# A change to a kernel

A Trainium2 kernel in raw Bass. Each change is traced through the code before it is run; then its result is given, and at the end why.

## The inputs

From the reference program:

~~~python
D_MODEL = 1024
BATCH = 1
SEQ = 1024
DEPTH = 1
DEC_BATCH = 8
DEC_SEQ = 1
PAST_LEN = 256
PAGE_SIZE = 128
N_HEADS = 8
HEAD_DIM = 64
V_DIM = 2 * HEAD_DIM
QK_WIDTH = N_HEADS * 2 * HEAD_DIM
ATTN_WIDTH = N_HEADS * V_DIM
ROPE_THETA = 10000.0
Q_BLOCK = 128
POOL_WINDOWS = (2, 4, 8, 16)
POOL_GROUPS = len(POOL_WINDOWS)
POOL_GROUP_DIM = 128
POOL_WIDTH = POOL_GROUPS * POOL_GROUP_DIM
POOL_OUT_DIM = D_MODEL // POOL_GROUPS
POOL_BUF = max(POOL_WINDOWS) - 1
N_BRANCHES = 2
IN_COLS = 2 * QK_WIDTH + ATTN_WIDTH + POOL_WIDTH + N_BRANCHES * D_MODEL
N_GROUPS = 4
EXPERTS_PER_GROUP = 4
N_EXPERTS = N_GROUPS * EXPERTS_PER_GROUP
TOP_K_IN_GROUP = 2
EXPERT_FF = D_MODEL // 4
LN_EPS = 1e-5
SUBLN_EPS = 1e-5
N_MOD = 6
kernel_name = "hybrid_pool_diffattn_hmoe_decode_step"
~~~

The reference program's inputs, by name, type and shape:

~~~text
x_prompt: float32 [1, 1024, 1024]
x_sample: float32 [8, 1, 1024]
cache_k: float32 [1, 20, 128, 8, 2, 64]
cache_v: float32 [1, 20, 128, 8, 128]
state_pool: float32 [1, 8, 15, 512]
page_table: int32 [8, 2]
c_prompt: float32 [1, 1024]
c_sample: float32 [8, 1024]
w_ada: float32 [1, 1024, 6144]
b_ada: float32 [1, 6144]
w_in: float32 [1, 1024, 5632]
lambda_q1: float32 [1, 64]
lambda_k1: float32 [1, 64]
lambda_q2: float32 [1, 64]
lambda_k2: float32 [1, 64]
subln_g: float32 [1, 128]
w_pool: float32 [1, 4, 128, 256]
pool_scale: float32 [1, 1024]
w_out: float32 [1, 1024, 1024]
ln1_g: float32 [1, 1024]
ln1_b: float32 [1, 1024]
w_group: float32 [1, 1024, 4]
b_group: float32 [1, 4]
w_router: float32 [1, 1024, 16]
b_router: float32 [1, 16]
w_e_gate: float32 [1, 16, 1024, 256]
w_e_up: float32 [1, 16, 1024, 256]
w_e_down: float32 [1, 16, 256, 1024]
ln2_g: float32 [1, 1024]
ln2_b: float32 [1, 1024]
~~~

## The kernel

This version passes the check below. Parts that the changes do not touch are left out, as marked.

~~~python
from contextlib import ExitStack
import numpy as np
import concourse.bass as bass
from concourse import mybir
F32 = mybir.dt.float32
F32R = mybir.dt.float32r
BF16 = mybir.dt.bfloat16
I32 = mybir.dt.int32
U32 = mybir.dt.uint32
ALU = mybir.AluOpType
ACT = mybir.ActivationFunctionType
AX = mybir.AxisListType
P = 128
D = 1024
KC = D // P
SEQ = 1024
NS = 8
T = SEQ + NS
PIECE = T // 3
NT = SEQ // P
H = 8
# ... lines 22 to 36 left out
SLOT_TILES = (2 * T + NE * (P - 1)) // P
# ... lines 38 to 49 left out
def constants():
# ... lines 51 to 76 left out
    pos = np.concatenate([np.arange(SEQ), np.full(NS, PAST)]).astype(np.float32)
# ... lines 78 to 81 left out
    def __init__(self, sem, per, first=0):
        self.sem, self.per, self.first = sem, per, first
    def wait(self, eng, h, k):
        eng.wait_ge(self.sem, h * self.per + (self.first + k + 1))
# ... lines 86 to 89 left out
        self.sem, self.last = sem, last
    def wait(self, eng, value):
        eng.wait_ge(self.sem, self.last + value)
class Chain:
    def __init__(self, eng, sem):
        self.eng, self.sem, self.base, self.n = eng, sem, 0, 0
# ... lines 96 to 118 left out
def _build(nc, ctx, I, O):
# ... lines 120 to 123 left out
    def dram(name, shape, dt=F32):
        return nc.dram_tensor(name, shape, dt, kind="Internal").ap()
# ... lines 126 to 128 left out
    F = sb("F", [P, NF], F32)
# ... lines 130 to 136 left out
        def take(self, n, *dims):
            a = self.t[:, self.at:self.at + n]
            self.at += n
            assert self.at <= self.size, (self.at, self.size)
            if len(dims) == 2:
                a = a.rearrange("p (a b) -> p a b", a=dims[0])
            if len(dims) == 3:
                a = a.rearrange("p (a b c) -> p a b c", a=dims[0], b=dims[1])
            return a
# ... lines 146 to 149 left out
    S = ctx.enter_context(nc.psum_tensor("S", [P, 2048], F32))
# ... lines 151 to 170 left out
    ks = smp.take(8)
    sE = smp.take(16, 8, 2)
    sT = smp.take(32, 2, 16)
    wsum = smp.take(16, 2, 8)
    dgw = smp.take(8)
    stat = smp.take(12, 2, 6)
    mv = smp.take(2)
    rstd1 = smp.take(1)
# ... lines 179 to 185 stand in the diff
    x_p = I["x_prompt"].rearrange("b s d -> (b s) d")
    x_s = I["x_sample"].rearrange("b s d -> (b s) d")
    w_in = I["w_in"][0].rearrange("(k p) n -> p k n", p=P)
    w_ada = I["w_ada"][0].rearrange("(k p) n -> p k n", p=P)
    y_p = O[0].rearrange("b s d -> (b s) d")
    y_s = O[1].rearrange("b s d -> (b s) d")
    nk_p = O[2].rearrange("l b (t p) h m d -> (l b) p t h (m d)", p=P)
    nv_p = O[3].rearrange("l b (t p) h d -> (l b) p t h d", p=P)
# ... lines 194 to 204 left out
    v_chain, a_chain, p_chain = sem("vector_chain"), sem("scalar_chain"), sem("gpsimd_chain")
    f = Pool_(F, NF)
    cossin = f.take(2 * T, 2, T)
    xr = f.take(9 * D, 9, D)
    crow = f.take(D)
    AW = 256
    modrow = [crow[:, D - AW * (b + 1):D - AW * b] for b in range(3)]
    ada_from = f.at - 3 * AW
    badab = [f.take(AW) for _ in range(3)]
    sTc = f.take(72, 8, 9)
    adaw = [f.take(KC * AW, KC, AW) for _ in range(2)]
    ada_one = f.at - KC * AW
    adaw.append(f.take(KC * AW, KC, AW))
    ada_end = f.at
    f.at = NF - 1344
    h32 = [f.take(512) for _ in range(2)]
    lamv = f.take(256, 4, 64)
    hs32 = f.take(64, 8, 8)
    NADA = NMOD * D // AW
# ... lines 224 to 233 left out
    hT = [r.take(KC * T, KC, T) for _ in range(2)]
    whl = [[r.take(KC * P, KC, P) for _ in range(2)] for _ in range(2)]
# ... lines 236 to 251 left out
    f.take(2 * T)
    ubuf = [f.take(16 + T) for _ in range(2)]
    sA = f.take(16 + SEQ)
    sB = f.take(16 + SEQ)
    pooled = f.take(T)
    poolo = [f.take(T) for _ in range(2)]
# ... lines 258 to 264 left out
    f.at = NF - 128
    upo = f.take(128)
    r1 = Pool_(R, NR)
    r1.at = r_heads + 4 * SEQ
    plr = [r1.take(T) for _ in range(2)]
    wpr = [r1.take(256) for _ in range(2)]
# ... lines 271 to 287 left out
    f.take(2 * T)
    cosT, sinT = cossin[:, 0, :], cossin[:, 1, :]
    Pr = f.take(2 * SEQ, 2, SEQ)
    Wt = f.take(3 * SEQ, 3, SEQ)
    gate0 = [f.take(PIECE) for _ in range(2)]
    gate1 = f.take(T)
    poolc = f.take(T)
    O32 = f.take(T)
    sqr = f.take(T)
    kout = f.take(SEQ, 8, P)
    vt32 = f.take(SEQ, 8, P)
    KV = f.take(16 * P, 16, P)
    q32, k32, v32 = f.take(T), f.take(T), f.take(T)
    assert f.at - 3 * T >= ada_one + KC * AW // 2 - KC * P
    swp = [f.take(PIECE) for _ in range(2)]
    wraw2 = [f.take(KC * P, KC, P) for _ in range(2)]
    wraw = wraw2
    assert f_pool <= f.at - 2 * KC * P and f.at - KC * P <= NF - 1344
# ... lines 306 to 310 left out
    Bd = sqr[:, 0:1024].rearrange("p (b f) -> p b f", b=8)
    r2 = Pool_(R, NR)
    r2.at = r_heads
    qhl = [r2.take(SEQ) for _ in range(2)]
    khl = [r2.take(SEQ) for _ in range(2)]
    vhl = [r2.take(SEQ, 8, P) for _ in range(2)]
    wt = [[r2.take(512, 2, 256) for _ in range(2)] for _ in range(2)]
    def ev(name, per, first=0):
        return Event(sem(name), per, first)
    s_ready, smax, exp_done, comb = ev("s_ready", 8), ev("smax", 8), ev("exp_done", 8), ev("comb", 8)
    t_ready, wt_hi, wt_lo, pv_done = ev("t_ready", 10), ev("wt_hi", 10), ev("wt_lo", 10), ev("pv_done", 10)
# ... lines 322 to 327 left out
    pnT_ready, w8_done, os_ready, os_copied = ev("pnT_ready", 1), ev("w8_done", 1), ev("os_ready", 1), ev("os_copied", 1)
    osT_ready, osT_copied = ev("osT_ready", 1), ev("osT_copied", 1)
    sq_done, ms_ready, ln_done, rst_done = ev("sq_done", 1), ev("ms_ready", 3), ev("ln_done", 3), ev("rst_done", 1)
    gate0_used = ev("gate0_used", 3)
    merged = ev("merged", 1)
    k_landed, v_landed = sem("kpages_landed"), sem("vpages_landed")
    poolc_landed = sem("poolc_landed")
    mg_st = sem("merged_stored")
# ... lines 336 to 342 stand in the diff
    g1b, l1g, l1b, sc2b, sh2b = at(7872), at(18160), at(16096), at(19192), at(20216)
    h2t = [at(8904), at(9936)]
    h2T = at(10968).rearrange("p (k n) -> p k n", k=KC)
    sc2s, g1s, sh2s = at(14048), at(15072), at(12000)
    wo32 = [at(a) for a in (18160, 19192, 20216, 12000, 13024)]
    f = Pool_(F, NF)
    f.at = 21240
    wrgv = f.take(KC * 20, KC, 20)
    brg = f.take(20)
    rlv = f.take(180, 9, 20)
    assert f.at <= NF - 18 * SLOT_TILES - P
# ... lines 354 to 360 stand in the diff
    def at3(n):
        t = NT if n == 0 else n - 1
        return t, NS if n == 0 else P
    wo_landed = [Again(ld_ada[i], 32 * ABUF.count(i)) for i in range(3)] + [Again(swap_landed[i], 64 * 3 * H) for i in range(2)]
    x3_landed, X3 = pool_st, 16 * 4
    off3_done, norm3_done = Again(comb.sem, 8 * H), Again(wt_hi.sem, 10 * H)
    mb_hi, mb_lo = Again(v_hi.sem, H), Again(bd_done.sem, H)
    wo_hi, wo_lo = sem("wo_hi"), sem("wo_lo")
    tab_landed = sem("tab_landed")
    m_landed = [Again(sem(f"m_landed{i}"), 0) for i in range(2)] + [Again(state_st, 16)]
    m_hi, m_lo = sem("m_hi"), sem("m_lo")
    wout_ready, wout_used = sem("wout_ready"), sem("wout_used")
# ... lines 373 to 388 left out
    M1, M2, M12, slotf = [f.take(144, 9, 16) for _ in range(4)]
# ... lines 390 to 397 left out
    oh_g, esel, oh1, oh2 = [f.take(36, 9, 4) for _ in range(4)]
    rt36 = [f.take(36, 9, 4) for _ in range(2)]
    r9 = [f.take(9) for _ in range(4)]
# ... lines 401 to 403 left out
    f.at = NF - 18 * SLOT_TILES - P
    row_ids = f.take(P)
    tile_w = f.take(18 * SLOT_TILES, 18, SLOT_TILES)
    r3.at = KC * 512 * 4 + 2 * D * 2
    row_hot = r3.take(18 * P, 18, P)
    r3.at = KC * 512 * 2
    tile_hot = r3.take(18 * SLOT_TILES, 18, SLOT_TILES)
    tile_tok = r3.take(18 * SLOT_TILES, 18, SLOT_TILES)
# ... lines 412 to 415 left out
    raw_g, raw_u = [[at(a, KC * FF).rearrange("p (k n) -> p k n", k=KC) for a in pair] for pair in ((12000, 0), (14048, 2048))]
    raw_d = [at(a, 2 * D).rearrange("p (k n) -> p k n", k=2) for a in (4096, 6144)]
# ... lines 418 to 421 left out
    assert f_tables + 3 * D <= NF - 18 * SLOT_TILES
    r4 = Pool_(R, NR)
    gu = [[r4.take(KC * 512, KC, 512) for _ in range(2)] for _ in range(2)]
    dn = [[r4.take(2 * D, 2, D) for _ in range(2)] for _ in range(2)]
    hg = [[r4.take(D, KC, P) for _ in range(2)] for _ in range(2)]
    aT = [r4.take(FF, 2, P) for _ in range(2)]
# ... lines 428 to 436 left out
    x5 = [at(a + D * i) for a in (12000, 0) for i in range(4)] + [at(14048)]
    ya = [at(4096 + D * i) for i in range(7)] + [at(20192), at(12000)]
    yb, g2s = [at(16096), at(20192)], at(13024)
    f = Pool_(F, NF)
    f.at = 11264
    total5 = [f.take(1) for _ in range(3)]
    nmean5 = [f.take(1) for _ in range(3)]
    square5 = [f.take(1) for _ in range(3)]
    rstd5 = [f.take(1) for _ in range(3)]
    aident = f.take(P)
    assert f.at <= 12000
    f.at = f_tables
    g2b, l2g, l2b = [f.take(D) for _ in range(3)]
# ... lines 450 to 481 left out
    LAST = 9 + 15 * (H - 1)
# ... lines 483 to 489 left out
    def ready(eng, g):
        eng.wait_ge(piece_ready.sem, 3 * U_CHUNKS + g + 1)
# ... lines 492 to 498 left out
    def _(sp):
        with nc.allow_non_contiguous_dma(reason="small tables by feature"):
# ... lines 501 to 563 left out
            def swap(g):
                h, n = kind(g)
                turn = 6 * h + n
                cols = slice((n % 3) * PIECE, (n % 3 + 1) * PIECE)
                dst, src_rows = swp[turn % 2], (q32, k32)[n // 3][:, cols]
# ... lines 569 to 574 left out
                if kind(g)[1] < 6:
                    swap(g)
                if g % 3 == 2 and g // 3 + 3 < N_CHUNKS:
                    chunk(g // 3 + 3)
            def rows_stored(h):
                kt_copied.wait(sp, h, 1)
                sp.dma_start(nk_p[0, :, :, h:h + 1, :].rearrange("p t a d -> p t (a d)"), kout).then_inc(kout_st, 16)
                kt_copied.wait(sp, h, 4)
                sp.dma_start(nv_p[0, :, :, h:h + 1, :].rearrange("p t a d -> p t (a d)"), vt32).then_inc(vout_st, 16)
# ... lines 584 to 591 stand in the diff
                if k >= 5:
                    sp.wait_ge(wo_lo, k - 4)
# ... lines 594 to 606 stand in the diff
                    sp.wait_ge(var_done, n - 1)
                sp.dma_start(x3[n % 2][0:rows, :], x_p[t * P:t * P + rows, :] if n else x_s).then_inc(x3_landed[n % 2], 16)
            def table(dst, src):
                sp.dma_start(dst, src).then_inc(tab_landed, 16)
            def first_w_out():
                chunk_split(sp, N_CHUNKS - 2)
                chunk_split(sp, N_CHUNKS - 1)
                for k in range(3):
# ... lines 615 to 625 left out
            def first_columns():
                columns3(0)
                columns3(1)
                table(g1b, mod_d[0:1, 2 * D:3 * D].to_broadcast([P, D]))
            def last_tables():
                for k in range(5, 8):
                    w_out_chunk(k)
                gate0_used.wait(sp, H - 1, 2)
                table(l1b, I["ln1_b"].to_broadcast([P, D]))
                os_ready.wait(sp, H - 1, 0)
                table(g1s[0:NS, :], mod_d[1:9, 2 * D:3 * D])
# ... lines 637 to 642 stand in the diff
                    sp.wait_ge(wo_lo, k + 1)
                    table(dst, src.to_broadcast([P, D]))
                table(sh2s[0:NS, :], mod_d[1:9, 3 * D:4 * D])
                t_ready.wait(sp, H - 1, 9)
                rows3(1)
            chunk(2)
            for g in range(9):
                piece_loads(g)
            page_of = [sp.value_load(pt[0:1, n:n + 1], min_val=0, max_val=N_PHYS - 1) for n in range(16)]
            sp.wait_ge(ada_done, NADA)
            pages(0, ck, k_landed)
            for h in range(H):
                for i in range(8):
                    if i == 1:
                        rows_stored(h)
                        if h == H - 1:
                            first_w_out()
                    if i == 4 and h:
# ... lines 661 to 667 stand in the diff
                        sp.dma_start(poolc, pool_d[h]).then_inc(poolc_landed, 16)
                        if h == H - 1:
                            first_columns()
                        sT_done.wait(sp, h, 0)
                        pages(h, cv, v_landed)
                    for g in step_pieces(h, i):
                        piece_loads(g)
                if h < H - 1:
                    os_ready.wait(sp, h, 0)
                    pages(h + 1, ck, k_landed)
# ... lines 678 to 684 stand in the diff
            columns3(6)
            rows3(3)
            columns3(7)
            rows3(4)
            columns3(8)
            sp.wait_ge(h2_done, 1)
            sp.wait_ge(wout_used, 1)
            sp.dma_start(raw_g[0], I["w_e_gate"][0, 0].rearrange("(k p) n -> p k n", p=P)).then_inc(e_landed[0], 16)
# ... lines 693 to 735 left out
            sp.dma_start(g2b, mod_d[0:1, 5 * D:6 * D].to_broadcast([P, D])).then_inc(tab5, 16)
            sp.dma_start(l2g, I["ln2_g"].to_broadcast([P, D])).then_inc(tab5, 16)
            sp.dma_start(l2b, I["ln2_b"].to_broadcast([P, D])).then_inc(tab5, 16)
# ... lines 739 to 756 left out
            for t in range(NT + 1):
                out_ready.wait(sp, t + 1)
                sp.dma_start(y_p[t * P:(t + 1) * P, :] if t < NT else y_s, ya[t][0:P if t < NT else NS, :]).then_inc(out_st.sem, 16)
                if t == 2:
                    sp.dma_start(x5[NT][0:NS, :], x1_d[SEQ:T, :]).then_inc(x5_landed[2].sem, 16)
                    sp.dma_start(g2s[0:NS, :], mod_d[1:9, 5 * D:6 * D]).then_inc(tab5, 16)
            out_st.wait(sp, 16 * (NT + 1))
    @block.tensor
    def _(pe):
        mm, tr = nc.tensor.matmul, nc.tensor.transpose
        def mm3(out, w, m, start=True, stop=True):
            mm(out, w[0], m[1], start=start, stop=False)
            mm(out, w[1], m[0], start=False, stop=False)
            return mm(out, w[0], m[0], start=False, stop=stop)
        pe.wait_ge(ld_c, 48)
        pe.wait_ge(silu_done, 1)
        for k in range(KC):
# ... lines 774 to 776 left out
        def ada(n, bank):
            pe.wait_ge(ld_ada[ABUF[n]], 32 * ada_turn(n))
            for k in range(KC):
                last = mm(bank[0:9, 0:AW], sTc[:, k, :], adaw[ABUF[n]][:, k, :], start=(k == 0), stop=(k == KC - 1))
# ... lines 781 to 807 left out
        def late(n):
# ... lines 809 to 812 left out
            for k in range(KC):
                for j in range(LANES):
                    last = mm(bank[32 * j:32 * j + 9, 0:LW], sTc[:, k, :], adaw[ABUF[n]][:, k, LW * j:LW * j + LW],
                              start=(k == 0), stop=(k == KC - 1), skip_group_check=True)
# ... lines 817 to 820 left out
        for k in range(KC):
# ... lines 822 to 824 left out
        def piece(b, s, bank, low):
            x = [t[:, :, s * PIECE:(s + 1) * PIECE] for t in hT]
            for k in range(KC):
# ... lines 828 to 830 left out
            for k in range(KC):
                last = mm(bank[:, 0:PIECE], whl[b][1][:, k, :], x[0][:, k, :], start=False, stop=(k == KC - 1))
# ... lines 833 to 838 left out
        def turn_u(g):
# ... lines 840 to 842 left out
            tr(UBANK[g][0:BUF, 0:P], ubuf[g % 2][:, 16 + SEQ - BUF:16 + SEQ], ident)
            tr(UBANK[g][0:NS, P:2 * P], ubuf[g % 2][:, 16 + SEQ:16 + T], ident).then_inc(uT_ready, 1)
        def pooling(g):
            pe.wait_ge(pool_split, 2 * (g + 1))
            pe.wait_ge(pl_hi, 2 * (g + 1))
            for c in range(2):
                for s in range(3):
# ... lines 850 to 852 left out
                    mm3(POOLBANK[n % 2][:, 0:PIECE], [w[:, c * P:(c + 1) * P] for w in wpr],
# ... lines 854 to 877 left out
        def kv_rows(h, n):
# ... lines 879 to 888 left out
            else:
                tr(bank[0:NS, 0:P], k32[:, SEQ:T], ident)
                last = tr(bank[0:NS, P:2 * P], v32[:, SEQ:T], ident)
            last.then_inc(kt_ready.sem, 1)
        def scores(h, i):
# ... lines 894 to 903 left out
            for a in range(0, L, 512):
                n = min(512, L - a)
                for x, y in ((0, 1), (1, 0), (0, 0)):
                    for m in range(2):
                        half = slice(HD * m, HD * m + HD)
                        mm(S[:, m * SEQ + a:m * SEQ + a + n], qhl[x][half, i * P:(i + 1) * P], khl[y][half, a:a + n],
                           start=(x == 0 and y == 1), stop=(x == 0 and y == 0), skip_group_check=True)
            for m in range(2):
                last = mm(S[:, m * SEQ + i * P:m * SEQ + L], identb[:, :], maskb[:, :], start=False, stop=True, skip_group_check=True)
            last.then_inc(s_ready.sem, 1)
# ... lines 914 to 935 left out
        def product(h, n):
# ... lines 937 to 944 left out
            for j in range(2):
                last = mm3(OB[:, 0:256], [v[:, 2 * g + j, :] for v in vhl], [w[:, j, :] for w in wt[n % 2]],
                           start=(g == 0 and j == 0), stop=(g == p and j == 1))
            last.then_inc(pv_done.sem, 1)
# ... lines 949 to 954 left out
        def squares(h):
# ... lines 956 to 963 left out
            for c in range(3):
                mm((SQBANK if h < H - 1 else SQLAST)[c][:, 0:PIECE], ones, sqr[:, c * PIECE:(c + 1) * PIECE], start=True, stop=True).then_inc(ms_ready.sem, 1)
# ... lines 966 to 982 left out
            for r in range(4):
                for j in range(4):
                    last = mm(TB[0][32 * j:32 * j + NS, 0:P], W8[:, 4 * r + j, :], KV[:, 4 * r + j, :],
                              start=(r == 0 and j > 0), stop=(r == 3), skip_group_check=True)
            last.then_inc(os_ready.sem, 1)
        def sample_columns(h):
            os_copied.wait(pe, h, 0)
            mm(TB[0][:, 0:NS], os32, const("lane"), start=True, stop=True).then_inc(osT_ready.sem, 1)
# ... lines 991 to 998 stand in the diff
                else:
                    exp_done.wait(pe, H - 1, 7)
                if n == 2 and 0 in halves:
                    ln_done.wait(pe, H - 1, 0)
            if k == KC - 1:
                mb_hi.wait(pe, n + 1)
                mb_lo.wait(pe, n + 1)
            if n == 0:
                pe.wait_ge(wo_hi, k + 1)
                pe.wait_ge(wo_lo, k + 1)
            for q in halves:
                last = mm3(WB[n][0:rows, 512 * q:512 * q + 512], [m[:, k, 0:rows] for m in mhl[n]],
                           [w[:, k, 512 * q:512 * q + 512] for w in wo], start=(k == 0), stop=(k == KC - 1))
            if k == KC - 1:
                last.then_inc(wout_ready, 1)
# ... lines 1014 to 1101 left out
        squares(H - 1)
        for k in range(5, 7):
            unit(1, k)
        for k in range(7):
            unit(2, k, (1,))
        for k in range(7):
            unit(2, k, (0,))
        for n in range(3):
            unit(n, 7)
# ... lines 1111 to 1121 stand in the diff
        def turn_rows3(n, c, bank):
            rows = at3(n)[1]
            if c == 0:
                pe.wait_ge(h2_done, n + 1)
            if bank is T0:
                pe.wait_ge(h2T_copied, 2 * n + c)
            for k in range(4 * c, 4 * c + 4):
                last = tr(bank[:, (k % 4) * P:(k % 4) * P + rows], h2t[n % 2][0:rows, k * P:(k + 1) * P], ident[0:rows, 0:rows])
            last.then_inc(h2T_ready, 1)
        def router(n):
            t, rows = at3(n)
            pe.wait_ge(h2T_copied, 2 * n + 2)
            for k in range(KC):
                last = mm(OB[0:rows, 20 * t:20 * t + 20], h2T[:, k, 0:rows], wrgv[:, k, :], start=(k == 0), stop=(k == KC - 1))
# ... lines 1136 to 1167 left out
        def turn_rows(n, b, landed, later):
# ... lines 1169 to 1171 left out
            for k in range(KC):
# ... lines 1173 to 1176 left out
        def gate_up(n, b, later):
# ... lines 1178 to 1181 left out
            for q in range(2):
# ... lines 1183 to 1185 left out
                for k in range(4 * q, 4 * q + 4):
                    last = mm3(Sb[b], [x[:, k, :] for x in hg[b]], [w[:, k, :] for w in gu[b]], start=(k == 0), stop=(k == KC - 1))
# ... lines 1188 to 1195 left out
        def down(n, b, later):
# ... lines 1197 to 1202 left out
            for q in range(2):
                for c in range(2):
                    last = mm3(Sb[2 + q], [a[:, c, :] for a in aT], [w[:, c, 512 * q:512 * q + 512] for w in dn[b]],
                               start=(c == 0), stop=(c == 1))
            last.then_inc(dn_used, 1)
        def tile4(n, b, landed, before, more=True):
# ... lines 1209 to 1233 left out
        for t in range(NT + 1):
            rows = P if t < NT else NS
            bank = WB[t % 3]
# ... lines 1237 to 1239 left out
            for q in range(2):
                cols = slice(512 * q, 512 * q + 512)
                mm(bank[0:rows, cols], aident[0:rows, 0:rows], x5[t][0:rows, cols], start=True, stop=False)
            mul5.wait(pe, t + 1)
            for q in range(2):
                cols = slice(512 * q, 512 * q + 512)
                last = mm(bank[0:rows, cols], ident[0:rows, 0:rows], ya[t][0:rows, cols], start=False, stop=True)
            last.then_inc(sum5.sem, 1)
    @block.scalar
    def _(act):
# ... lines 1250 to 1253 left out
        def act_(out, in_, func=ACT.Copy, **kw):
            return nc.scalar.activation(out, in_, func, **kw)
# ... lines 1256 to 1263 left out
        act_(hT[0][:, :, SEQ:T], hs32).then_inc(h_hi, 1)
# ... lines 1265 to 1309 left out
        def split(s):
            act.wait_ge(w_landed[s % 2], raw_landed(s))
            if s >= 2:
                ready(act, 3 * (s - 2) + 2)
            act_(whl[s % 2][0], wraw2[s % 2]).then_inc(w_hi.sem, 1)
        def take(g):
            h, n = kind(g)
            cols = slice((n % 3) * PIECE, (n % 3 + 1) * PIECE)
            if n in (0, 3) and h:
                qk_lo.wait(act, h - 1, 0)
            if n in (3, 6) and h:
                kt_ready.wait(act, h - 1, 4)
            if n == 12 and h:
                if h < H - 1:
                    merged.wait(act, h - 1, 0)
                else:
                    kt_ready.wait(act, h, 4)
            ready(act, g)
            bank = PBANK[g % 2][:, 0:PIECE]
            if n < 9:
                act_((q32, k32, v32)[n // 3][:, cols], bank).then_inc(piece_copied.sem, 1)
            elif n < 12:
                turn = 3 * h + n - 9
                if turn == 0:
                    for b in range(2):
                        act.wait_ge(pool_st[b], 16 * 4)
                if h == H - 1:
                    qk_lo.wait(act, h, 0)
                elif turn >= 2:
                    act.wait_ge(gate0_used.sem, turn - 1)
                act_(gate0[turn % 2] if h < H - 1 else q32[:, cols], bank, ACT.Tanh, scale=0.5).then_inc(piece_copied.sem, 1)
            else:
                act_((gate1 if h < H - 1 else k32)[:, cols], bank, ACT.Tanh, scale=0.5).then_inc(piece_copied.sem, 1)
            if g % 3 == 2 and g // 3 + 2 < N_CHUNKS and g != 8:
                split(g // 3 + 2)
# ... lines 1345 to 1361 left out
        def operands_qk(h):
            if h:
                s_ready.wait(act, h - 1, 7)
            piece_rope.wait(act, h, 5)
            act_(qhl[0], q32[:, 0:SEQ], ACT.Copy, scale=SCALE)
            act_(khl[0], k32[:, 0:SEQ]).then_inc(qk_hi.sem, 1)
        def operands_v(h):
            if h:
                pv_done.wait(act, h - 1, 9)
            kt_copied.wait(act, h, 3)
            act_(vhl[0], vt32).then_inc(v_hi.sem, 1)
        def exps(h, i):
# ... lines 1374 to 1378 left out
            act_(Pr[:, 1, 0:L], S[:, SEQ:SEQ + L], ACT.Exp, bias=nmax[:, 1:2], accum_out=esum[:, 1:2]).then_inc(exp_done.sem, 1)
        def weights(h, n):
            t_ready.wait(act, h, n)
            if n >= 2 or h:
                pv_done.wait(act, h, n - 2)
            act_(wt[n % 2][0], TB[0][:, :].rearrange("p (a b) -> p a b", a=2)).then_inc(wt_hi.sem, 1)
        def outputs(h, p):
            pv_done.wait(act, h, (p + 1) * (p + 2) // 2 - 1)
            if p == 0 and h:
                merged.wait(act, h - 1, 0)
            act_(O32[:, 256 * p:256 * p + 256], OB[:, 0:256]).then_inc(o_copied.sem, 1)
        def squares(h):
# ... lines 1391 to 1394 left out
            act_(sqr, O32, ACT.Square).then_inc(sq_done.sem, 1)
        def inverse_rms(h):
            for c in range(3):
                ms_ready.wait(act, h, c)
                act_(sqr[:, c * PIECE:(c + 1) * PIECE], (SQBANK if h < H - 1 else SQLAST)[c][:, 0:PIECE], ACT.Ln, scale=1.0 / P, bias=const("eps")).then_inc(ln_done.sem, 1)
            ln_done.wait(act, h, 2)
            act_(sqr, sqr, ACT.Exp, scale=-0.5).then_inc(rst_done.sem, 1)
# ... lines 1402 to 1406 left out
            for j in range(4):
                last = act_(os32[32 * j:32 * j + NS, :], TB[0][32 * j:32 * j + NS, 0:P])
            last.then_inc(os_copied.sem, 1)
        def sample_columns(h):
            osT_ready.wait(act, h, 0)
            act_(O32[:, SEQ:T], TB[0][:, 0:NS]).then_inc(osT_copied.sem, 1)
        def w_out_hi(k):
            wo_landed[k % 5].wait(act, 16 * (k // 5 + 1))
# ... lines 1415 to 1427 stand in the diff
        late(EARLY)
        late(EARLY + 1)
        w_split(1)
        for g in range(4):
            if 1 <= g < 3:
                w_split(g + 1)
            if g >= 2:
                act.wait_ge(pool_split, 2 * (g - 1))
# ... lines 1436 to 1460 left out
        for h in range(H):
            for i in range(8):
# ... lines 1463 to 1491 left out
                    weights(h, 0)
                    filler()
                    operands_v(h)
                    filler()
                if i == 3:
                    exps(h, i)
                    if h:
                        inverse_rms(h - 1)
# ... lines 1500 to 1505 stand in the diff
                    filler()
                    weights(h, 2)
                    filler()
                    if h == H - 1:
                        w_out_hi(0)
                if i == 5:
                    outputs(h, 1)
                    exps(h, i)
# ... lines 1514 to 1520 stand in the diff
                    weights(h, 3)
                    exps(h, i)
                    filler()
                    weights(h, 4)
                    filler()
# ... lines 1526 to 1532 stand in the diff
                        operands_qk(h + 1)
                    exps(h, i)
                    filler()
                    outputs(h, 2)
                    sample_rows(h)
                    filler()
                    if h == H - 1:
                        w_out_hi(5)
                    sample_columns(h)
        for n in range(6, 10):
            weights(H - 1, n)
            if n < 8:
# ... lines 1545 to 1559 stand in the diff
            act_(rstd1[0:rows, :], mv[0:rows, 1:2], ACT.Sqrt, bias=const("eps")[0:rows, :]).then_inc(std_done, 1)
        def normal(n):
            rows = at3(n)[1]
            off3_done.wait(act, n + 1)
            act_(y3[0:rows, :], y3[0:rows, :], ACT.Identity, scale=rstd1[0:rows, :], bias=off3[0:rows, :]).then_inc(norm3_done.sem, 1)
        def x1_store(n):
            t, rows = at3(n)
            act.wait_ge(x1_ready, n + 1)
            act.dma_start(x1_d[t * P:t * P + rows, :], x1t[n % 2][0:rows, :]).then_inc(x1_st[n % 2], 16)
        def h2_store(n):
            t, rows = at3(n)
            act.wait_ge(h2_done, n + 1)
            act.dma_start(h2_d[t * P:t * P + rows, :], h2t[n % 2][0:rows, :]).then_inc(h2_st[n % 2], 16)
        def columns(n, c, bank):
            rows = at3(n)[1]
            act.wait_ge(h2T_ready, 2 * n + c + 1)
            if n:
# ... lines 1577 to 1610 stand in the diff
        ca(3)
        cb(3)
        deviation(5)
        normal(5)
        h2_store(4)
        x1_store(5)
        ca(4)
        deviation(6)
# ... lines 1619 to 1645 left out
        def gate_up_hi(n, b, landed):
            act.wait_ge(e_landed[b], landed)
            for q in range(2):
                k = slice(4 * q, 4 * q + 4)
# ... lines 1650 to 1678 left out
        def tile4(n, b, i, before, more=True):
# ... lines 1680 to 1691 left out
        act.wait_ge(wout_ready, NT + 1)
# ... lines 1693 to 1707 left out
        def total(t):
            rows = P if t < NT else NS
            sum5.wait(act, t + 1)
            act_(x5[t][0:rows, :], WB[t % 3][0:rows, :], ACT.Identity, accum_out=total5[t % 3][0:rows, :]).then_inc(total_done.sem, 1)
        def squared(t):
            rows = P if t < NT else NS
            mean_done.wait(act, t + 1)
            act_(WB[t % 3][0:rows, :], x5[t][0:rows, :], ACT.Square, bias=nmean5[t % 3][0:rows, :], accum_out=square5[t % 3][0:rows, :]).then_inc(square_done.sem, 1)
            square_done.wait(act, t + 1)
            act_(rstd5[t % 3][0:rows, :], square5[t % 3][0:rows, :], ACT.Sqrt, scale=1.0 / D, bias=const("eps")[0:rows, :]).then_inc(std5.sem, 1)
# ... lines 1718 to 1723 left out
    def _(dve):
        V = Chain(dve, v_chain)
        TT, TS, STT = nc.vector.tensor_tensor, nc.vector.tensor_scalar, nc.vector.scalar_tensor_tensor
# ... lines 1727 to 1770 left out
        V(TT(hT[1][:, :, SEQ:T], hs32, hT[0][:, :, SEQ:T].bitcast(F32), ALU.subtract))
# ... lines 1772 to 1776 left out
        V(TT(neglam, lamt[:, 1:2], lamt[:, 0:1], ALU.subtract))
        V(TS(neglam, neglam, LAM_INIT, None, ALU.subtract))
# ... lines 1779 to 1789 left out
        def pooled_rows(g, win):
# ... lines 1791 to 1793 left out
            for l in range(g + 1):
                w, dst = 1 << l, (sA, sB)[l % 2]
                V(TT(dst[:, 16:16 + SEQ], cur[:, 16:16 + SEQ], cur[:, 16 - w:16 - w + SEQ], ALU.add))
                cur = dst
            V(TT(cur[:, 16:32], cur[:, 16:32], const("corr")[:, 16 * g:16 * g + 16], ALU.mult))
            V(STT(out=pooled[:, 0:SEQ], in0=cur[:, 16:16 + SEQ], scalar=1.0 / win, in1=ub[:, 16:16 + SEQ], op0=ALU.mult, op1=ALU.subtract))
            V(rsum(ssum, stall[:, g, :].rearrange("p (b r) -> p b r", b=NS)[:, :, 16 - win:BUF]))
            us = ub[:, 16 + SEQ:16 + T]
            V(TT(ssum, ssum, us, ALU.add))
            mark(STT(out=pooled[:, SEQ:T], in0=ssum, scalar=1.0 / win, in1=us, op0=ALU.mult, op1=ALU.subtract), pooled_done, g + 1)
            dve.wait_ge(pl_hi, 2 * g + 1)
            mark(TT(wpr[1], wp32[:, g, :], wpr[0].bitcast(F32), ALU.subtract), pool_split, 2 * g + 1)
            dve.wait_ge(pl_hi, 2 * g + 2)
            mark(TT(plr[1], pooled, plr[0].bitcast(F32), ALU.subtract), pool_split, 2 * g + 2)
        for g, win in enumerate(WIN):
            pooled_rows(g, win)
        def rope(g):
            h, n = kind(g)
            turn = 6 * h + n
            cols = slice((n % 3) * PIECE, (n % 3 + 1) * PIECE)
            rows, other = (q32, k32)[n // 3][:, cols], swp[turn % 2]
            dve.wait_ge(swap_landed[turn % 2], 64 * (turn // 2 + 1))
            V(TT(rows, rows, cosT[:, cols], ALU.mult))
            V(TT(other, other, sinT[:, cols], ALU.mult))
            TT(rows, rows, other, ALU.add).then_inc(piece_rope.sem, 1)
        def operands_qk(h):
            piece_rope.wait(dve, h, 5)
            V(nc.vector.tensor_copy(qs, q32[:, SEQ:T]))
            V(nc.vector.tensor_copy(ks, k32[:, SEQ:T]))
            qk_hi.wait(dve, h, 0)
            V(STT(out=qhl[1], in0=q32[:, 0:SEQ], scalar=SCALE, in1=qhl[0].bitcast(F32), op0=ALU.mult, op1=ALU.subtract))
            TT(khl[1], k32[:, 0:SEQ], khl[0].bitcast(F32), ALU.subtract).then_inc(qk_lo.sem, 1)
        def operands_v(h):
            v_hi.wait(dve, h, 0)
            TT(vhl[1], vt32, vhl[0].bitcast(F32), ALU.subtract).then_inc(v_lo.sem, 1)
# ... lines 1829 to 1836 left out
        def maxima(h, i):
            L = (i + 1) * P
            s_ready.wait(dve, h, i)
            if i < 4:
                nc.vector.tensor_reduce(nmax[:, 0:1], S[:, 0:L], AX.X, ALU.max, negate=True)
                nc.vector.tensor_reduce(nmax[:, 1:2], S[:, SEQ:SEQ + L], AX.X, ALU.max, negate=True).then_inc(smax.sem, 1)
# ... lines 1843 to 1859 left out
        def weights(h, n):
            wt_hi.wait(dve, h, n)
            TT(wt[n % 2][1], TB[0][:, :].rearrange("p (a b) -> p a b", a=2), wt[n % 2][0].bitcast(F32), ALU.subtract).then_inc(wt_lo.sem, 1)
# ... lines 1863 to 1893 left out
        def pool_gate(h, k):
# ... lines 1895 to 1898 left out
            cols = slice(k * PIECE, (k + 1) * PIECE)
            STT(out=poolc[:, cols], in0=gate0[turn % 2] if h < H - 1 else q32[:, cols], scalar=1.0, in1=poolc[:, cols], op0=ALU.add, op1=ALU.mult).then_inc(gate0_used.sem, 1)
        def merge(h):
# ... lines 1902 to 1908 left out
            V(STT(out=O32, in0=sqr, scalar=sublng, in1=O32, op0=ALU.mult, op1=ALU.mult))
            gate0_used.wait(dve, h, 2)
            TT(poolc, poolc, O32, ALU.add).then_inc(merged.sem, 1)
        def tables3():
            chunk_split(dve, N_CHUNKS - 1)
            V(nc.vector.memset(rlv, 0.0))
            V(nc.vector.memset(Mb[:, :], 0.0))
            V(nc.vector.memset(segs, 1.0))
            V(nc.vector.memset(segs.rearrange("p (e j) -> p e j", e=16)[:, :, 0:1], 0.0))
            dve.wait_ge(tab_landed, 16 * TABLES)
            V(TS(sc2b, sc2b, 1.0, None, ALU.add))
            V(TS(sc2s[0:NS, :], sc2s[0:NS, :], 1.0, None, ALU.add))
# ... lines 1921 to 1931 stand in the diff
            TT(mhl[n][1][:, 7, 0:rows], poolc[:, t * P:t * P + rows], mhl[n][0][:, 7, 0:rows].bitcast(F32), ALU.subtract).then_inc(mb_lo.sem, 1)
        def ropes(h, i):
            for g in step_pieces(h, i):
                if kind(g)[1] < 6:
                    rope(g)
        def chunk_lo(h, i):
            for g in step_pieces(h, i):
                c = g // 3 + 2
                if g % 3 == 2 and c < N_CHUNKS:
# ... lines 1941 to 1944 left out
                    TT(whl[c % 2][1], wraw2[c % 2], whl[c % 2][0].bitcast(F32), ALU.subtract).then_inc(w_lo.sem, 1)
# ... lines 1946 to 1948 left out
        for h in range(H):
            for i in range(8):
# ... lines 1951 to 1971 left out
                    page_products(h)
                    weights(h, 0)
                    combine(h, i)
                    ropes(h, 1)
                    operands_v(h)
                if i == 3:
                    combine(h, i)
                    ropes(h, 2)
# ... lines 1980 to 1985 stand in the diff
                    page_scores(h)
                    if h == H - 1:
                        w_out_lo(0)
                if i == 5:
                    page_max(h)
                    combine(h, i)
# ... lines 1992 to 1998 stand in the diff
                    weights(h, 3)
                    weights(h, 4)
                    combine(h, i)
                    pool_gate(h, 1)
# ... lines 2003 to 2009 stand in the diff
                        operands_qk(h + 1)
                    combine(h, i)
                    pool_gate(h, 2)
                    if h == H - 1:
                        w_out_lo(5)
        for n in range(6, 10):
# ... lines 2016 to 2032 stand in the diff
                V(nc.vector.bn_stats(stat[0:rows, q, :], y[:, 512 * q:512 * q + 512]))
            mark(nc.vector.bn_aggr(mv[0:rows, :], stat[0:rows, :, :].rearrange("p a b -> p (a b)")), var_done, n + 1)
        def offset3(n):
            rows = at3(n)[1]
            dve.wait_ge(std_done, n + 1)
            V(nc.vector.reciprocal(rstd1[0:rows, :], rstd1[0:rows, :]))
            STT(out=off3[0:rows, :], in0=mv[0:rows, 0:1], scalar=-1.0, in1=rstd1[0:rows, :], op0=ALU.mult, op1=ALU.mult).then_inc(off3_done.sem, 1)
        def affine3(n):
            b, rows = n % 2, at3(n)[1]
            x = x1t[b][0:rows, :]
            norm3_done.wait(dve, n + 1)
            if n >= 2:
                dve.wait_ge(x1_st[b], 16 * (n // 2))
            V(TT(x, y3[0:rows, :], l1g[0:rows, :], ALU.mult))
            mark(TT(x, x, l1b[0:rows, :], ALU.add), x1_ready, n + 1)
        def scaled3(n):
            b, rows = n % 2, at3(n)[1]
            if n == 0:
                dve.wait_ge(mg_st, 16 * H)
            if n >= 2:
                dve.wait_ge(h2_st[b], 16 * (n // 2))
                dve.wait_ge(h2T_ready, 2 * n - 2)
            V(TT(h2t[b][0:rows, :], x1t[b][0:rows, :], (sc2b if n else sc2s)[0:rows, :], ALU.mult))
        def shifted3(n):
            b, rows = n % 2, at3(n)[1]
            mark(TT(h2t[b][0:rows, :], h2t[b][0:rows, :], (sh2b if n else sh2s)[0:rows, :], ALU.add), h2_done, n + 1)
        for n in range(9):
            sums3(n)
            if n:
                scaled3(n - 1)
            offset3(n)
# ... lines 2064 to 2083 left out
        mark(TT(rt36[1], gl, bc(r9[0], 4), ALU.subtract), route_exp, 1)
# ... lines 2085 to 2092 left out
        mark(TT(r9[3], r9[3], r9[2], ALU.subtract), route_exp, 2)
# ... lines 2094 to 2115 left out
        V(TT(slotb, slot2, slotr, ALU.subtract))
# ... lines 2117 to 2120 left out
        for c in range(2):
            half = slice(9 * c, 9 * c + 9)
# ... lines 2123 to 2141 left out
        def gate_lo(n, b):
            for q in range(2):
                k = slice(4 * q, 4 * q + 4)
                dve.wait_ge(g_hi, n * 4 + (2 * q + 1))
                TT(gu[b][1][:, k, 0:FF], raw_g[b][:, k, :], gu[b][0][:, k, 0:FF].bitcast(F32), ALU.subtract).then_inc(g_lo, 1)
                dve.wait_ge(g_hi, n * 4 + (2 * q + 2))
                TT(gu[b][1][:, k, FF:2 * FF], raw_u[b][:, k, :], gu[b][0][:, k, FF:2 * FF].bitcast(F32), ALU.subtract).then_inc(u_lo, 1)
# ... lines 2149 to 2153 left out
        def act_lo(n):
            dve.wait_ge(avT_hi, n + 1)
            TT(aT[1], PB[:, 0:FF].rearrange("p (a b) -> p a b", a=2), aT[0].bitcast(F32), ALU.subtract).then_inc(avT_lo, 1)
        def rows_lo(n, b):
            for q in range(2):
                dve.wait_ge(hg_hi, n * 2 + (q + 1))
                TT(hg[b][1][:, 4 * q:4 * q + 4, :], TB[q][:, :].rearrange("p (a b) -> p a b", a=4),
                   hg[b][0][:, 4 * q:4 * q + 4, :].bitcast(F32), ALU.subtract).then_inc(hg_lo, 1)
        def down_lo(n, b):
            for c in range(2):
                dve.wait_ge(dn_hi, n * 2 + (c + 1))
                TT(dn[b][1][:, c, :], raw_d[b][:, c, :], dn[b][0][:, c, :].bitcast(F32), ALU.subtract).then_inc(dn_lo, 1)
        def tile4(n, b, before, more=True):
# ... lines 2167 to 2200 left out
        def mean5(t):
            rows = P if t < NT else NS
            total_done.wait(dve, t + 1)
            TS(nmean5[t % 3][0:rows, :], total5[t % 3][0:rows, :], -1.0 / D, None, ALU.mult).then_inc(mean_done.sem, 1)
# ... lines 2205 to 2219 left out
    def _(pool):
        for m in range(16):
            cols = slice(512 * (m % 2), 512 * (m % 2) + 512)
            pool.wait_ge(h_hi, m + 1)
            nc.gpsimd.tensor_tensor(hT[1][:, m // 2, cols], h32[m % 2], hT[0][:, m // 2, cols].bitcast(F32), ALU.subtract).then_inc(h_lo, 1)
        def w_rest(g):
            pool.wait_ge(w_landed[g % 2], 16 * (g // 2 + 1))
            w_hi.wait_first(pool, g)
            nc.gpsimd.tensor_tensor(whl[g % 2][1], wraw[g % 2], whl[g % 2][0].bitcast(F32), ALU.subtract).then_inc(w_lo.sem, 1)
# ... lines 2229 to 2236 left out
        def chunk_rest(c):
            pool.wait_ge(w_landed[c % 2], raw_landed(c))
            pool.wait_ge(w_hi.sem, U_CHUNKS + c + 1)
            nc.gpsimd.tensor_tensor(whl[c % 2][1], wraw2[c % 2], whl[c % 2][0].bitcast(F32), ALU.subtract).then_inc(w_lo.sem, 1)
# ... lines 2241 to 2291 left out
OUTS = [(1, SEQ, D), (NS, 1, D), (1, 1, SEQ, H, 2, HD), (1, 1, SEQ, H, P), (1, 1, BUF, 512),
# ... lines 2293 to 2307 left out
~~~

## The check

Each version is built for the chip and then run in the instruction-level simulator with its race detector on. The run must end, and the outputs must be finite and agree with the reference within bounds. A version can fail by a data race, a semaphore race, a deadlock, NaN or inf, wrong values, a read of memory that it has not written, or a refusal by the build. The simulator fills memory that was never written with NaN and refuses most reads of bytes that still belong to an earlier tile.

## Change 1, to the kernel above

~~~diff
--- before.py
+++ after.py
@@ -179,7 +179,7 @@
     pt = sb("pt", [1, 16], I32)
     mod_d = dram("mod_d", [9, NMOD * D])
     pool_d = dram("pool_d", [8, P, T])
-    mg_d = dram("mg_d", [8, P, T])
+    mg_d = [dram(f"mg{part}_d", [8, P, T]).rearrange("k p n -> p k n") for part in ("hi", "lo")]
     x1_d = dram("x1_d", [T, D])
     h2_d = dram("h2_d", [T, D])
     y_d = dram("y_d", [SLOTS, D])
@@ -336,7 +336,6 @@
     kout_st, vout_st, kvs_st = sem("kout_stored"), sem("vout_stored"), sem("kvs_stored")
     def at(a, n=D):
         return F[:, a:a + n]
-    mt32 = [at(a).rearrange("p (k n) -> p k n", k=KC) for a in (0, 1024, 2064)]
     x3 = [at(3088), at(4112)]
     y3 = at(5136)
     x1t = [at(6160), at(17128)]
@@ -354,7 +353,10 @@
     r3 = Pool_(R, NR)
     wo = [r3.take(KC * D, KC, D) for _ in range(2)]
     r3.at = 2 * KC * T
-    mhl = [[r3.take(D, KC, P) for _ in range(2)] for _ in range(3)]
+    mhl = [[r3.take(D, KC, P) for _ in range(2)] for _ in range(5)]
+    MROWS = 4
+    MB = (0, 1, 2, 3, 4, 0, 1, 2, 3)
+    late_cols = slice((MROWS - 1) * P, SEQ)
     WB = [AB[:, :], S[:, 0:1024], S[:, 1024:2048]]
     off3 = resum[:, 0:1]
     TABLES = 13
@@ -584,8 +586,11 @@
                 sp.dma_start(nk_s[0, :, h:h + 1, :].rearrange("b a d -> b (a d)"), kso).then_inc(kvs_st, 16)
                 sp.dma_start(nv_s[0, :, h:h + 1, :].rearrange("b a d -> b (a d)"), vso).then_inc(kvs_st, 16)
             def merged_stored(h):
-                merged.wait(sp, h, 0)
-                sp.dma_start(mg_d[h], poolc).then_inc(mg_st, 16)
+                cols = late_cols if h == H - 1 else slice(0, T)
+                sp.wait_ge(m_hi, h + 1)
+                sp.dma_start(mg_d[0][:, h, cols], sqr[:, cols]).then_inc(mg_st, 16)
+                sp.wait_ge(m_lo, h + 1)
+                sp.dma_start(mg_d[1][:, h, cols], poolc[:, cols]).then_inc(mg_st, 16)
             wov = I["w_out"][0].rearrange("(k p) n -> p k n", p=P)
             def w_out_chunk(k):
                 b = k % 5
@@ -594,13 +599,21 @@
                     sp.wait_ge(wo_hi, k - 4)
                 sp.dma_start(wo32[b], wov[:, k, :]).then_inc(wo_landed[b].sem, 16)
             def columns3(n):
-                b, (t, rows) = n % 3, at3(n)
-                heads = 7 if n < 3 else 8
+                t, rows = at3(n)
+                heads = 7 if n < MROWS else 8
+                if n == 0:
+                    ready(sp, LAST + 5)
+                if n == 2:
+                    s_ready.wait(sp, H - 1, 7)
+                if n == MROWS:
+                    pv_done.wait(sp, H - 1, 9)
+                    sp.wait_ge(mg_st, 32 * H)
                 if n >= 3:
-                    sp.wait_ge(mg_st, 16 * H)
-                    sp.wait_ge(m_hi, n - 2)
-                    sp.wait_ge(m_lo, n - 2)
-                sp.dma_start(mt32[b][:, 0:heads, 0:rows], mg_d.rearrange("k p n -> p k n")[:, 0:heads, t * P:t * P + rows]).then_inc(m_landed[b].sem, 16)
+                    m_landed[n % 3].wait(sp, 32 * (n // 3))
+                if n >= 5:
+                    sp.wait_ge(wout_ready, n - 4)
+                for part in range(2):
+                    sp.dma_start(mhl[MB[n]][part][:, 0:heads, 0:rows].bitcast(F32), mg_d[part][:, 0:heads, t * P:t * P + rows]).then_inc(m_landed[n % 3].sem, 16)
             def rows3(n):
                 t, rows = at3(n)
                 if n >= 2:
@@ -637,6 +650,7 @@
                 table(sc2s[0:NS, :], mod_d[1:9, 4 * D:5 * D])
                 comb.wait(sp, H - 1, 7)
                 columns3(2)
+                columns3(3)
                 rows3(0)
                 for k, dst, src in ((5, l1g, I["ln1_g"]), (6, sc2b, mod_d[0:1, 4 * D:5 * D]), (7, sh2b, mod_d[0:1, 3 * D:4 * D])):
                     sp.wait_ge(wo_hi, k + 1)
@@ -661,7 +675,7 @@
                         merged_stored(h - 1)
                     if i == 5:
                         if h:
-                            sp.wait_ge(mg_st, 16 * h)
+                            sp.wait_ge(mg_st, 32 * h)
                         else:
                             for b in range(2):
                                 sp.wait_ge(pool_st[b], 16 * 4)
@@ -678,7 +692,6 @@
                 else:
                     last_tables()
             merged_stored(H - 1)
-            columns3(3)
             columns3(4)
             columns3(5)
             rows3(2)
@@ -991,8 +1004,7 @@
         def unit(n, k, halves=(0, 1)):
             rows = at3(n)[1]
             if k == 0:
-                pe.wait_ge(m_hi, n + 1)
-                pe.wait_ge(m_lo, n + 1)
+                m_landed[n].wait(pe, 32)
                 if n == 0:
                     copied(pe, LAST + 4)
                     copied(pe, LAST + 5)
@@ -1111,11 +1123,13 @@
         def project(n, q, ks):
             b = n % 3
             if q == 0 and ks[0] == 0:
-                pe.wait_ge(m_hi, n + 1)
-                pe.wait_ge(m_lo, n + 1)
+                m_landed[n % 3].wait(pe, 32 * (n // 3 + 1))
+                if n < MROWS:
+                    mb_hi.wait(pe, n + 1)
+                    mb_lo.wait(pe, n + 1)
                 pe.wait_ge(wout_used, n - 2)
             for k in ks:
-                last = mm3(WB[b][:, 512 * q:512 * q + 512], [m[:, k, :] for m in mhl[b]],
+                last = mm3(WB[b][:, 512 * q:512 * q + 512], [m[:, k, :] for m in mhl[MB[n]]],
                            [w[:, k, 512 * q:512 * q + 512] for w in wo], start=(k == 0), stop=(k == KC - 1))
             if q == 1 and ks[-1] == KC - 1:
                 last.then_inc(wout_ready, 1)
@@ -1415,13 +1429,10 @@
             if k == 0:
                 ready(act, LAST + 5)
             act_(wo[0][:, k, :], wo32[k % 5]).then_inc(wo_hi, 1)
-        def merged_hi(n):
-            rows = at3(n)[1]
-            m_landed[n].wait(act, 16)
-            ready(act, LAST + 5)
-            if n == 2:
-                s_ready.wait(act, H - 1, 7)
-            act_(mhl[n][0][:, 0:7, 0:rows], mt32[n][:, 0:7, 0:rows]).then_inc(m_hi, 1)
+        def merged_hi(h):
+            cols = late_cols if h == H - 1 else slice(0, T)
+            merged.wait(act, h, 0)
+            act_(sqr[:, cols].bitcast(F32R), poolc[:, cols]).then_inc(m_hi, 1)
         def last_hi(n):
             t, rows = at3(n)
             act_(mhl[n][0][:, 7, 0:rows], poolc[:, t * P:t * P + rows]).then_inc(mb_hi.sem, 1)
@@ -1500,6 +1511,8 @@
                     filler()
                     filler()
                 if i == 4:
+                    if h:
+                        merged_hi(h - 1)
                     outputs(h, 0)
                     weights(h, 1)
                     exps(h, i)
@@ -1514,7 +1527,6 @@
                     page_exps(h)
                     filler()
                     if h == H - 1:
-                        merged_hi(0)
                         w_out_hi(1)
                         w_out_hi(2)
                 if i == 6:
@@ -1526,7 +1538,6 @@
                     if h == H - 1:
                         w_out_hi(3)
                         w_out_hi(4)
-                        merged_hi(1)
                 if i == 7:
                     weights(h, 5)
                     if h < H - 1:
@@ -1545,15 +1556,11 @@
                 w_out_hi(n)
         outputs(H - 1, 3)
         squares(H - 1)
-        merged_hi(2)
         inverse_rms(H - 1)
         merged.wait(act, H - 1, 0)
-        for n in range(3):
+        for n in range(MROWS):
             last_hi(n)
-        def tile3(n):
-            m_landed[n % 3].wait(act, 16 * (n // 3 + 1))
-            act.wait_ge(wout_ready, n - 2)
-            act_(mhl[n % 3][0], mt32[n % 3]).then_inc(m_hi, 1)
+        merged_hi(H - 1)
         def deviation(n):
             rows = at3(n)[1]
             act.wait_ge(var_done, n + 1)
@@ -1577,34 +1584,28 @@
                 act.wait_ge(rl_ready, n)
             act_(h2T[:, 4 * c:4 * c + 4, 0:rows], bank[:, :].rearrange("p (a b) -> p a b", a=4)[:, :, 0:rows]).then_inc(h2T_copied, 1)
         ca, cb = (lambda n: columns(n, 0, T0)), (lambda n: columns(n, 1, T0))
-        tile3(3)
         deviation(0)
         normal(0)
-        tile3(4)
         x1_store(0)
         deviation(1)
         normal(1)
-        tile3(5)
         h2_store(0)
         x1_store(1)
         ca(0)
         deviation(2)
         normal(2)
-        tile3(6)
         cb(0)
         h2_store(1)
         x1_store(2)
         ca(1)
         deviation(3)
         normal(3)
-        tile3(7)
         cb(1)
         h2_store(2)
         x1_store(3)
         ca(2)
         deviation(4)
         normal(4)
-        tile3(8)
         cb(2)
         h2_store(3)
         x1_store(4)
@@ -1921,11 +1922,10 @@
         def w_out_lo(k):
             dve.wait_ge(wo_hi, k + 1)
             TT(wo[1][:, k, :], wo32[k % 5], wo[0][:, k, :].bitcast(F32), ALU.subtract).then_inc(wo_lo, 1)
-        def merged_lo(n):
-            b, rows, heads = n % 3, at3(n)[1], 7 if n < 3 else 8
-            dve.wait_ge(m_hi, n + 1)
-            TT(mhl[b][1][:, 0:heads, 0:rows], mt32[b][:, 0:heads, 0:rows], mhl[b][0][:, 0:heads, 0:rows].bitcast(F32), ALU.subtract)\
-                .then_inc(m_lo, 1)
+        def merged_lo(h):
+            cols = late_cols if h == H - 1 else slice(0, T)
+            dve.wait_ge(m_hi, h + 1)
+            TT(poolc[:, cols].bitcast(F32R), poolc[:, cols], sqr[:, cols], ALU.subtract).then_inc(m_lo, 1)
         def last_lo(n):
             t, rows = at3(n)
             mb_hi.wait(dve, n + 1)
@@ -1980,6 +1980,8 @@
                     if h:
                         merge(h - 1)
                 if i == 4:
+                    if h:
+                        merged_lo(h - 1)
                     weights(h, 1)
                     combine(h, i)
                     weights(h, 2)
@@ -1992,7 +1994,6 @@
                     page_weights(h)
                     pool_gate(h, 0)
                     if h == H - 1:
-                        merged_lo(0)
                         w_out_lo(1)
                         w_out_lo(2)
                 if i == 6:
@@ -2003,7 +2004,6 @@
                     if h == H - 1:
                         w_out_lo(3)
                         w_out_lo(4)
-                        merged_lo(1)
                 if i == 7:
                     weights(h, 5)
                     if h < H - 1:
@@ -2016,17 +2016,15 @@
             weights(H - 1, n)
             if n < 8:
                 w_out_lo(n)
-        merged_lo(2)
         merge(H - 1)
-        for n in range(3):
+        for n in range(MROWS):
             last_lo(n)
+        merged_lo(H - 1)
         def sums3(n):
             b, rows = n % 2, at3(n)[1]
             y = y3[0:rows, :]
             dve.wait_ge(wout_ready, n + 1)
             mark(STT(out=y, in0=(g1b if n else g1s)[0:rows, :], scalar=1.0, in1=WB[n % 3][0:rows, :], op0=ALU.add, op1=ALU.mult), wout_used, n + 1)
-            if n < 6:
-                merged_lo(n + 3)
             dve.wait_ge(x3_landed[b], X3 + 16 * (n // 2 + 1))
             V(STT(out=y, in0=x3[b][0:rows, :], scalar=ALPHA, in1=y, op0=ALU.mult, op1=ALU.add))
             for q in range(2):
~~~

### Trace

1. Hunks in order.
- `mg_d`: one DRAM tensor becomes two (hi, lo), viewed `p k n`.
- `mt32` (F columns 0, 1024, 2064) is removed.
- `mhl` goes from 3 to 5 pairs in R; `MROWS = 4`, `MB`, and `late_cols` (384:1024) are new.
- `merged_stored`: waits on `m_hi`/`m_lo`, makes two stores (`sqr`, `poolc`), so `mg_st` gains 32 a head.
- `columns3`: loads straight into `mhl`, with new waits.
- `last_tables` gains `columns3(3)`; the step-5 wait becomes `32 * h`; the later `columns3(3)` goes.
- PE `unit` and `project` wait on `m_landed` in place of `m_hi`/`m_lo`.
- ACT: `merged_hi(h)` writes `sqr`; `tile3` goes; `last_hi` runs 4 times.
- DVE: `merged_lo(h)` rewrites `poolc`; `last_lo` runs 4 times; `merged_lo(n + 3)` leaves `sums3`.

2. F addresses, with T = 1032 and PIECE = 344, taking the pool from 0: cos/sin 0..2064, Pr to 4112, Wt to 7184, gate0 to 7872, gate1 to 8904, `poolc` 8904..9936, O32 to 10968, `sqr` 10968..12000. The phase-3 names agree with this: `g1b` at 7872 is gate1, and `h2t = [at(8904), at(9936)]` are `poolc` and O32. `h2T` at 10968 is `sqr`.

3. R placement: `mhl` starts at 2*8*1032 = 16512, each pair 2048 wide. Pairs 0 and 1 match the size of `whl` (4*1024, taken directly after `hT`). `r_heads` is left out; if it is 20608, pair 2 is `qhl`, pair 3 `khl`, pair 4 `vhl`. The waits fit: `ready(sp, LAST + 5)` for n = 0, `s_ready.wait(sp, H - 1, 7)` for n = 2 (n = 3 follows it on SP), `pv_done.wait(sp, H - 1, 9)` for n = 4. The end, 26752, is still inside the r2 buffers under that layout.

4. Are the pairs recycled safely? n = 5 goes to pair 0 and waits `wout_ready` ≥ 1; n = 6 waits 2, n = 7 waits 3, n = 8 waits 4. `unit`/`project` of the earlier occupant ends with that increment, so this closes. `m_landed` has two 16s per tile: n = 0 reaches 32, n = 3 waits 32 before adding and PE waits `32 * (n // 3 + 1)` = 64, n = 8 reaches 96. The two DMAs in flight share a semaphore, but only the full 32 is awaited, which is sound by the Trainium skill's DMA rule that the full count means all data landed.

5. Who writes head 7 for n = 0..3? `heads = 7` there, and `last_hi`/`last_lo` write `mhl[n][..][:, 7]` for t = 8, 0, 1, 2. Tile n = 4 is t = 3, starting at column 384, which is where `late_cols` begins; `columns3(4)` waits `mg_st` ≥ 256. PE waits `mb_hi`/`mb_lo` at `n < MROWS`. No unwritten read appears.

6. Middle head, h = 3. DVE `merge(2)` at i = 3 reads `sqr`, then writes `poolc` and increments `merged`. At i = 4 ACT `merged_hi(2)` waits on `merged`, writes `sqr`, m_hi = 3. DVE `merged_lo(2)` waits m_hi ≥ 3, subtracts in place, m_lo = 3. SP stores both. At i = 5 SP waits `mg_st` ≥ 96 before reloading `poolc`. No cycle shows: ACT and DVE need nothing from this store before making it possible.

7. Does `Bd = sqr[:, 0:1024]` collide with the `sqr` store? Its writers are left out. It is presumably built from `qs`, which DVE writes in `operands_qk(h + 1)` at i = 7. By then `pool_gate(h, 0)` at i = 5 should have waited for `poolc`, which SP loads only after `mg_st` ≥ 32h. That wait itself is left out, so this stays open, without an adverse finding.

8. Legality: ACT and DVE write SBUF under an F32R bitcast, as rounded operands for the later matmuls. `columns3` bitcasts the destination to F32, so the SP DMA makes no cast. The skill ties casting DMAs to GpSimd, and here source and destination are both float32. Nothing printed refuses it.

9. Every remaining user of `mg_st` must follow the doubling. Printed users: `merged_stored` (16 + 16), step 5 (`32 * h`), `columns3(4)` (`32 * H`), and DVE `scaled3`: `if n == 0: dve.wait_ge(mg_st, 16 * H)`. The last is unchanged at 128. Before the change 128 was the total after head 7; now the total is 256, and 128 is reached after head 3. SP passes `mg_st` ≥ 128 at head 4, step 5, so this wait is long met in phase 3.

10. What did it guard? `scaled3(0)` writes `h2t[0][0:8, :]`, F columns 8904..9928, partitions 0..7. That is `poolc`. The last store, `sp.dma_start(mg_d[1][:, h, cols], poolc[:, cols])` with h = 7, reads `poolc` columns 384..1024 on all 128 partitions, so F 9288..9928 is shared.

11. Does another edge order the store's completion before that write? DVE runs `last_lo(0..3)`, `merged_lo(7)` (m_lo = 8, only now may SP issue the store), `sums3(0)`, `offset3(0)`, then `sums3(1)`, `scaled3(0)`. The waits:
- `wout_ready` ≥ 2 comes from PE `unit(0, 7)` and `unit(1, 7)`, which need `mb_hi`/`mb_lo` and the tiles loaded in `first_columns`, not the store.
- `x3_landed` for n = 0 and 1 comes from `rows3(0)` and `rows3(1)` in `last_tables`, issued before `merged_stored(H - 1)`.
- `tab_landed` is likewise met by loads issued before the store, the last of them in `last_tables`.
- `std_done` and `norm3_done` come from ACT's `deviation`/`normal`, which wait only on `var_done` and `off3_done`.
- The first SP action that sees the store complete is `columns3(4)`, which feeds `project(4)`, that is `wout_ready` = 5.
None of these reaches DVE before `scaled3(0)`. A few loop lines are left out, but the printed guard for this buffer is the stale one.

12. The `sqr` side may have the same fault. ACT `ca(0)` writes `h2T` at 10968, columns of k = 0..3 (width 8 rows at 128k), after `h2T_ready`, which follows `h2_done` ≥ 1. The `sqr` store of head 7 reads columns 384..1024, so column 384 (k = 3) is shared, and ACT has no other printed wait on `mg_st`. In time the DMA would probably finish several microseconds earlier, since `sums3(0)` and `sums3(1)` each take several passes over 1024 columns. The values would then be right, but DVE's write of `h2t[0]` is still unordered.

13. Weighing. Buffer recycling, head 7 coverage, counts on `m_landed` and the build side close or show no fault. The missed constant `16 * H` leaves DVE's write of `h2t[0]` unordered with the DMA read of `poolc`, on every schedule. The race detector is forecast to report a data race in SBUF, on `poolc`/`h2t[0]` first.

Verdict before the run: it fails with a data race (chance of passing: 7 in 100).

### Result

The version failed with a data race.

~~~text
RaceCondition: Single-core race (core 0)
WRITE(F) without proper synchronization with prior op READ(F) that updates merged_stored to 256, but this WRITE only waited on merged_stored >= 224. The prior op is SDMA packets on HWDGE queue of SP (qSPDynamicHW) engines 0,1,2,3,4,5,6,7,8,9,10,11,12,13,14,15 (#665 on engine 0).
Prior Instruction I-1661 :  SP DMACopy wait:S[m_lo]>=8 out=[dt.float32@mglo_d_set+925056:[[1032, 128], [1, 640]]] in=[dt.float32@F_set+9288:[[22442, 128], [1, 640]]] queue=qSPDynamicHW mode=Copy oob_is_err=True cce_op=AluOpType.bypass single_packet=False ant_dge_precooked=True  update:S[merged_stored]+=16
Current Instruction I-14130 : DVE TensorTensor wait:S[merged_stored]>=128 out=[dt.float32@F_set+8904:[[22442, 8], [1, 1024]]] in=[dt.float32@F_set+6160:[[22442, 8], [1, 1024]], dt.float32@F_set+14048:[[22442, 8], [1, 1024]]] op=AluOpType.mult  update:S[vector_chain]++1
~~~

## Trying a fix

Steps 9 to 11 found this fault. The WRITE is `scaled3(0)` on F+8904, waiting for `merged_stored` >= 128; the prior READ is the F+9288 store reaching 256. The detector's >= 224 still misses it. `16 * H` must become `32 * H`; step 12's `h2T` write follows that wait through `h2_done`.

~~~diff
--- before.py
+++ after.py
@@ -2047,5 +2047,5 @@
             b, rows = n % 2, at3(n)[1]
             if n == 0:
-                dve.wait_ge(mg_st, 16 * H)
+                dve.wait_ge(mg_st, 32 * H)
             if n >= 2:
                 dve.wait_ge(h2_st[b], 16 * (n // 2))
~~~

Two stores of 16 over eight heads total 256, so the wait covers both final reads before `h2t[0]` is written, and `h2T` follows through `h2_done` and `h2T_ready`. SP needs only `m_hi` and `m_lo` at 8, both raised before this wait, so no cycle appears. The remaining risk is a fault the first one hid: tiles 3 to 8, whose pair reuse and counts closed on paper, or a left-out consumer. Chance of passing: 86 in 100.

The patched version passed the check.

The patched version passed the simulator check, was not run on a chip, and cures the fault: `scaled3(0)` now waits for both final stores. It keeps the whole change. The forecast's "SP needs only `m_hi` and `m_lo` at 8" is too narrow: SP must first pass the waits of `last_tables`, such as `wo_lo` and `t_ready`. The printed ones are met without `scaled3(0)`, so they close no cycle either. No other printed wait on `mg_st` needs mending.

## Why change 1 failed

The deciding rule is that a compute engine may overwrite a buffer which a DMA issued by SP reads, as here, only after a wait, its own or one ordered before it, shows that DMA complete. The Trainium skill's DMA page ties completion to the full increment, so a wait on `mg_st` has to name the total that includes the last store. Before the change, one store of 16 per head made `16 * H` that total.

On a chip nothing orders the overwrite after the DMA's read either, so the low parts of head 7 could be stored corrupted. Whether timing would lose that race is not run.

The trace in hindsight. Steps 9 to 11 decided it, and they hold: the unchanged constant, the shared columns and the absence of another edge to `scaled3(0)`.

The second fault, suspected in step 12 and not named in the message, is none and needed no edit of its own, since PE's first `h2T_ready` comes after `project(4, 0, ...)` has waited for the loads of `columns3(4)`, which SP issues after `mg_st` ≥ 256. The patched version's pass also answers step 7's open `Bd` doubt and step 3's layout as far as the simulator checks them. Step 3 rested on a guessed `r_heads`, step 7 on left-out lines, and the timing estimate in step 12 on a guess.

To carry over. When a change raises the number of increments per round on a semaphore, recompute every wait constant on it across all engines, including waits in code the diff does not touch that guard reuse of the stored buffer.
